# A change to a kernel

A Trainium2 kernel in raw Bass. Each change is traced through the code before it is run; then its result is given, and at the end why.

## The inputs

From the reference program:

~~~python
D_MODEL = 1024
BATCH = 1
SEQ = 128
DEPTH = 2
DEC_BATCH = 1
DEC_SEQ = 256
PAST_LEN = 128
GRID_W = 64
N_MIXERS = 2
N_HGRN_LAYERS = (DEPTH + 1) // 2
N_ATTN_LAYERS = DEPTH // 2
HGRN_HEADS = D_MODEL // 128
HGRN_DK = D_MODEL // HGRN_HEADS
HGRN_DV = D_MODEL // HGRN_HEADS
HGRN_CHUNK = 32
DIFF_HEADS = 8
DIFF_QK_DIM = D_MODEL // (2 * DIFF_HEADS)
DIFF_V_DIM = D_MODEL // DIFF_HEADS
ROPE_THETA = 10000.0
Q_BLOCK = 128
MOE_GROUPS = 4
MOE_EXPERTS_PER_GROUP = 4
MOE_N_EXPERTS = MOE_GROUPS * MOE_EXPERTS_PER_GROUP
MOE_TOP_K = 2
MOE_D_FF = D_MODEL // 2
EPS = 1e-6
kernel_name = "hybrid_hgrn2_diffattn_hmoe_diffusion_step"
~~~

The reference program's inputs, by name, type and shape:

~~~text
x_prompt: float32 [1, 128, 1024]
x_sample: float32 [1, 256, 1024]
c: float32 [1, 1024]
cache_k: float32 [1, 1, 128, 8, 2, 64]
cache_v: float32 [1, 1, 128, 8, 128]
state_hgrn: float32 [1, 1, 2, 8, 128, 128]
c_ctx: float32 [1024]
norm_g: float32 [2, 2, 1024]
w_ada: float32 [2, 1024, 6144]
b_ada: float32 [2, 6144]
hgrn_w_in: float32 [1, 1024, 5120]
hgrn_lb_logits: float32 [1, 2, 1024]
hgrn_onorm_g: float32 [1, 128]
hgrn_w_out: float32 [1, 1024, 1024]
attn_w_qkv: float32 [1, 1024, 3072]
attn_qn_g: float32 [1, 64]
attn_kn_g: float32 [1, 64]
attn_lambda: float32 [1, 4, 64]
attn_subln_g: float32 [1, 128]
attn_w_out: float32 [1, 1024, 1024]
moe_w_group: float32 [2, 1024, 4]
moe_b_group: float32 [2, 4]
moe_w_expert: float32 [2, 1024, 16]
moe_b_expert: float32 [2, 16]
moe_w_gate: float32 [2, 16, 1024, 512]
moe_w_up: float32 [2, 16, 1024, 512]
moe_w_down: float32 [2, 16, 512, 1024]
~~~

## The kernel

This version passes the check below. Parts that the changes do not touch are left out, as marked.

~~~python
from contextlib import ExitStack
import numpy as np
import concourse.bass as bass
from concourse import mybir
ALU = mybir.AluOpType
ACT = mybir.ActivationFunctionType
F32 = mybir.dt.float32
I32 = mybir.dt.int32
U8 = mybir.dt.uint8
X_AXIS = mybir.AxisListType.X
P = 128
D = 1024
KC = D // P
T = 3
TOK = T * P
HEADS = 8
LEVELS = 7
PAIRED = 5
EXPERTS = 16
GROUPS = 4
SLOTS = 64
PAIRS = EXPERTS // 2
DFF = 512
EPS = 1e-6
DQK = 64
GRID_W = 64
# ... lines 27 to 35 stand in the diff
    for name, n in (("ident", P), ("tri", P), ("iota", P), ("ones", P),
                    ("rope", 2 * 2 * DQK), ("over", 5), ("first", 4), ("base", EXPERTS), ("pad", 1)):
        CONST[name] = (at, at + n)
        at += n
    return at
N_CONST = const_layout()
def shape_constants():
# ... lines 43 to 47 left out
    put("ident", np.eye(P))
    put("tri", i[:, None] < i[None, :])
    put("iota", np.tile(i % SLOTS, (P, 1)))
    put("ones", np.ones((P, P)))
    half = DQK // 2
# ... lines 53 to 62 left out
    put("over", np.tile(np.arange(1, 6) * SLOTS, (P, 1)))
    put("first", np.tile([4, 3, 2, 1], (P, 1)))
    put("base", np.tile(np.arange(EXPERTS) * SLOTS, (P, 1)))
# ... lines 66 to 76 left out
class Chain:
    def __init__(self, eng, sem):
        self.eng, self.sem, self.n, self.turn = eng, sem, 0, 0
    def __call__(self, ins):
        self.n += 1
        ins.then_inc(self.sem, 1)
        self.eng.wait_ge(self.sem, self.turn + self.n)
def trunk(nc, a, out):
    with ExitStack() as ctx:
        def sb(name, shape, dt=F32, within=ctx):
            return within.enter_context(nc.sbuf_tensor(name, shape, dt))
        def sem(name):
            return ctx.enter_context(nc.semaphore(name))
        ring = [sb(f"ring{s}", [P, 4096]) for s in range(RING)]
        x = sb("x", [P, T, D])
        xn = sb("xn", [P, T, D])
        uT = sb("uT", [P, KC, TOK])
        gates = sb("gates", [P, 2, D])
# ... lines 95 to 111 left out
        lam = sb("lam", [P, 8])
        ssq = sb("ssq", [P, T * HEADS])
        bank = [ctx.enter_context(nc.psum_tensor(f"bank{b}", [P, 512], F32)) for b in range(8)]
        def const(name):
            return con[:, CONST[name][0]:CONST[name][1]]
        ident, tri, iota, ones = const("ident"), const("tri"), const("iota"), const("ones")
# ... lines 118 to 121 left out
            return ring[slot][:, :].rearrange("p (k f n) -> p k f n", k=KC, f=4)
        def down_rows(slot):
            return ring[slot][:, :].rearrange("p (g j n) -> p g j n", g=2, j=2)
        full = [[sem(f"full{n}_{s}") for s in range(RING)] for n in range(2)]
        used = [[sem(f"used{n}_{s}") for s in range(RING)] for n in range(2)]
# ... lines 127 to 133 stand in the diff
            mean_ready=("mean", 0, 3), o_mean=("mean", 1, 3), mean2=("mean", 2, 3),
            root=("root", 0, 3), o_root=("root", 1, 3), root2=("root", 2, 3),
            xn_ready=("xn_ready", 0, 6), xn2_ready=("xn_ready", 3, 6),
            xT_done=("xT_done", 0, 24), oT_done=("xT_done", 8, 24), xT2_done=("xT_done", 16, 24),
            uT_act=("uT_act", 0, 12), oT_act=("uT_act", 4, 12), uT2_act=("uT_act", 8, 12),
# ... lines 139 to 141 left out
            gate_mm=("gate_mm", 0, 8), gate_ready=("gate_ready", 0, 8), out_mm=("out_mm", 0, 6),
            x_updated=("x_updated", 0, 6), logit_mm=("logit_mm", 0, 1), logit_biased=("logit_biased", 0, 1),
            logit_T=("logit_T", 0, 1), group_centred=("group_centred", 0, 1), group_exp=("group_exp", 0, 1),
            expert_centred=("expert_centred", 0, 1), expert_exp=("expert_exp", 0, 1), selected=("selected", 0, 1),
            rank_mm=("rank_mm", 0, 1), h_T=("h_T", 0, 6), h_act=("h_act", 0, 3), h_dve=("h_dve", 0, 3))
# ... lines 147 to 154 stand in the diff
        def need(eng, n, name, count):
            _, before, each = signals[name]
            eng.wait_ge(S[n][name], count + before + n * each)
        hg = {k: sem(f"hg_{k}") for k in (
            "states_in", "qzz", "q_ready", "zf_ready", "zb_ready", "v_ready",
# ... lines 160 to 167 stand in the diff
        uses_before = [[5, 5, 2, 2, 5, 5], [3, 3, 3, 3, 4, 4]]
        full_before = [[80, 80, 32, 32, 272, 272], [48, 48, 48, 48, 64, 64]]
        def hgrn_memory(stack):
            def t(name, shape, dt=F32):
                return sb("hg_" + name, shape, dt, stack)
            return dict(raw=t("raw", [P, 2, 512]), s0=t("s0", [P, 2 * HEADS, P]), sout=t("sout", [P, 2 * HEADS, P]),
                        q=t("q", [P, 2, TOK]), ff=t("ff", [P, 2, TOK]), kf=t("kf", [P, 2, TOK]),
                        fb=t("fb", [P, 2, TOK]), kb=t("kb", [P, 2, TOK]), kd=t("kd", [P, TOK]),
                        qaf=t("qaf", [P, TOK]), qab=t("qab", [P, TOK]), tf=t("tf", [P, TOK]), tb=t("tb", [P, TOK]),
                        att=t("att", [P, TOK]), v=t("v", [P, 2, T, P]), kbT=t("kbT", [P, 4, P]),
                        s1=t("s1", [P, 2, P]), sg=t("sg", [P, 2, 512]))
        def attn_memory(stack):
            def t(name, shape, dt=F32):
                return sb("at_" + name, shape, dt, stack)
            return dict(raw=t("raw", [P, 2, 512]), qT=t("qT", [P, HEADS, T, P]), kT=t("kT", [P, HEADS, 4, P]),
                        v=t("v", [P, T + 1, D]))
        def moe_memory(stack):
            def t(name, shape, dt=F32):
                return sb("moe_" + name, shape, dt, stack)
            return dict(h=t("h", [P, T, D]), own=t("own", [P, T, D]), lT=t("lT", [20, TOK]), lg=t("lg", [P, T, 20]),
                        r=t("r", [P, T, EXPERTS + 2]), sel=t("sel", [P, T, EXPERTS]),
                        sel2=t("sel2", [P, 2, T, EXPERTS]), place=t("place", [P, 2, T, EXPERTS]),
# ... lines 190 to 195 stand in the diff
                        sg=t("sg", [P, 2, 256]), hh=t("hh", [P, 2, 256]), hT=t("hT", [P, 2, 2, P]),
                        oe=t("oe", [P, 2, 512]))
        mem = {}
        for key, make in (("hgrn", hgrn_memory), ("attn", attn_memory), ("moe0", moe_memory)):
            with ExitStack() as stack:
                mem[key] = make(stack)
        mem["moe1"] = mem["moe0"]
        expert_rows = [nc.dram_tensor(f"expert_rows{n}", (EXPERTS, SLOTS, D), F32, kind="Internal").ap() for n in range(2)]
        HG, AT, MOE = mem["hgrn"], mem["attn"], mem["moe0"]
        AT["sq"] = xn[:, 0, :].rearrange("p (b n) -> p b n", b=2)
        AT["kp"] = xn[:, 1, :].rearrange("p (b n) -> p b n", b=2)
        AT["ck"] = xn[:, 2, :]
        at_tmp = uT[:, :, :].rearrange("p k t -> p (k t)")
        AT["rt"] = AT["raw"][:, 0, :]
        AT["probs"] = at_tmp[:, 0:1536].rearrange("p (b c n) -> p b c n", b=2, c=2)
        AT["a"] = at_tmp[:, 1536:2304].rearrange("p (b n) -> p b n", b=2)
        AT["aT"] = at_tmp[:, 2304:3072].rearrange("p (b n) -> p b n", b=2)
# ... lines 213 to 220 left out
        def expert_passes(eng, n, before, body, after=None):
            def whole(p, base):
                before(p)
                body(0, base, True, False)
                with eng.Fori(1, PAIRS - 1) as i:
                    body(i, base + i, False, False)
                body(PAIRS - 1, base + (PAIRS - 1), False, True)
                if after is not None:
                    after(p)
            whole(0, 0)
            count = passes(eng, n)
            with eng.If(count > 1):
                with eng.Fori(1, count) as p:
                    whole(p, p * PAIRS)
            return count
        block = ctx.enter_context(nc.Block())
        @block.sync
        def _(sp):
# ... lines 239 to 253 left out
            def experts(n):
                def body(i, it, first, last):
                    for slot, (name, e) in enumerate((("moe_w_gate", 0), ("moe_w_up", 0), ("moe_w_gate", 1),
                                                      ("moe_w_up", 1), ("moe_w_down", 0), ("moe_w_down", 1))):
                        sp.wait_ge(used[n][slot], it + uses_before[n][slot])
# ... lines 259 to 287 left out
            for b in range(4):
                sp.wait_ge(used[0][b], count * PAIRS + uses_before[0][b])
                ada(1, b, b, 0)
            for b in range(2):
                sp.wait_ge(used[0][4 + b], count * PAIRS + uses_before[0][4 + b])
# ... lines 293 to 301 left out
            sp.wait_ge(S[1]["added"], count * T)
# ... lines 303 to 306 left out
        def _(pe):
            mm = nc.tensor.matmul
# ... lines 309 to 332 left out
            def gate(n, raw, which):
                for q in range(4):
                    need(pe, n, "diag", 4 * which + q + 1)
                    mm(bank[q][:, :], ones, raw[:, q % 2, :], start=True, stop=True).then_inc(S[n]["gate_mm"], 1)
# ... lines 337 to 364 left out
            def experts(n):
# ... lines 366 to 396 left out
                def full_slot(slot, it):
                    pe.wait_ge(full[n][slot], it * 16 + (full_before[n][slot] + 16))
                def gather(half, it):
                    if half == 0:
                        pe.wait_ge(s["onehot"], it + 1)
                    for k in range(4):
                        for t in range(T):
                            last = mm(bank[half][:, k * P:(k + 1) * P],
# ... lines 405 to 407 left out
                def gate_up(e, part, it):
                    slot = 2 * e + part
                    full_slot(slot, it)
                    for k in range(KC):
                        for g in range(2):
                            last = mm(bank[2 + e][64 * g:64 * g + 64, 256 * part:256 * part + 256],
                                      m["xe"][:, k, 64 * e:64 * e + 64],
                                      cols(slot)[:, k, 256 * g:256 * g + 256],
                                      start=(k == 0), stop=(k == KC - 1))
                    last.then_inc(used[n][slot], 1)
                def down(it):
                    full_slot(4, it)
                    full_slot(5, it)
                    pe.wait_ge(s["oe_ready"], it * 2)
                    for half in range(2):
                        for g in range(2):
                            for j in range(2):
                                for e in range(2):
                                    last = mm(bank[5 + 2 * half][64 * e:64 * e + 64, :],
# ... lines 427 to 429 left out
                                    if half == 1 and g == 1 and j == 1:
                                        last.then_inc(used[n][4 + e], 1)
                        if half == 0:
                            last.then_inc(s["oe_mm"], 1)
# ... lines 434 to 442 stand in the diff
                    for e in range(2):
                        for j in range(2):
                            turned = nc.tensor.transpose(
                                bank[4][:, 256 * e + j * P:256 * e + (j + 1) * P],
                                m["hh"][:, e, :].rearrange("p (c two) -> p two c", two=2)[:, j, :], ident)
                    turned.then_inc(s["hT_done"], 1)
                    if not last:
# ... lines 450 to 460 stand in the diff
            pe.wait_ge(c_ready, 1)
            raw = HG["raw"]
            modulation(0, raw, [(b, b, 0) for b in range(4)])
            to_features(0, xn, "xn_ready", T, "x")
            def proj(h, b, turn, part):
                w = head_cols(4 + b)
                if part == 0:
                    pe.wait_ge(full[0][4 + b], turn * 64 + 64)
                if part < 6:
                    f = (0, 2, 3)[part // 2]
                    to = bank[part // 2]
                    if part % 2 == 0:
                        pe.wait_ge((hg["q_ready"], hg["zf_ready"], hg["zb_ready"])[part // 2], h)
                    for k in range(4 * (part % 2), 4 * (part % 2) + 4):
                        last = mm(to[:, 0:TOK], w[:, k, f, :], uT[:, k, :], start=(k == 0), stop=(k == KC - 1))
                    if part % 2 == 1:
                        last.then_inc(hg["qzz"], 1)
                else:
                    if part == 6:
                        pe.wait_ge(hg["v_ready"], h)
                    tiles, ks = {6: ((0, 1), range(KC)), 7: ((2,), range(4)), 8: ((2,), range(4, KC))}[part]
                    for t in tiles:
                        for k in ks:
                            last = mm(bank[3][:, t * P:(t + 1) * P], uT[:, k, t * P:(t + 1) * P], w[:, k, 1, :],
                                      start=(k == 0), stop=(k == KC - 1))
                    if part == 8:
                        last.then_inc(used[0][4 + b], 1)
            def tiles3(to, lhs, rhs):
                for t in range(T):
                    last = mm(to[:, t * P:(t + 1) * P], lhs[:, t * P:(t + 1) * P], rhs[:, t * P:(t + 1) * P],
                              start=True, stop=True)
                return last
            def blocks3(to, lhs, rhs, size):
                for t in range(T):
                    for g in range(P // size):
                        here = slice(t * P + g * size, t * P + (g + 1) * size)
# ... lines 497 to 506 left out
            def scan(h, b, turn, following, before):
# ... lines 508 to 543 left out
                pe.wait_ge(hg["v_ready"], h + 1)
# ... lines 545 to 548 left out
                pe.wait_ge(hg["o_out"], h)
# ... lines 550 to 553 left out
                for t, (sf, sbk) in ((1, (HG["s0"][:, h, :], HG["s1"][:, 1, :])),
                                     (2, (HG["s1"][:, 0, :], HG["s0"][:, h + HEADS, :]))):
                    to, here = bank[7][:, t * P:(t + 1) * P], slice(t * P, (t + 1) * P)
# ... lines 557 to 603 left out
            def turn_heads(m):
                pe.wait_ge(at["normed"], m + 1)
                if m >= 2:
                    pe.wait_ge(at["qkT"], m - 1)
# ... lines 608 to 610 left out
                last.then_inc(at["turned"], 1)
            for m, slot in enumerate((4, 5, 0, 1, 2, 3)):
                pe.wait_ge(full[1][slot], 16 if slot >= 4 else 32)
                for t in range(T):
                    b = 3 * m + t
                    if b >= 2:
                        if b - 2 < 12:
                            pe.wait_ge(at["normed"], b - 1)
                        else:
                            pe.wait_ge(at["v_ready"], b - 2 - 12 + 1)
# ... lines 621 to 623 left out
                    last.then_inc(at["proj"], 1)
# ... lines 625 to 627 left out
            pe.wait_ge(at["v_ready"], 6)
            pe.wait_ge(at["qkT"], 12)
            modulation(1, raw, [(4 + b, slot, turn) for b, (slot, turn) in enumerate(
                ((4, 1), (5, 1), (0, 2), (1, 2), (2, 2), (3, 2), (4, 2), (5, 2)))])
            pe.wait_ge(at["cache_in"], 32)
# ... lines 633 to 645 left out
            def scores(u):
                h, t = units[u]
                lo, hi = key_tiles(t)
                if u >= 3:
                    pe.wait_ge(at["probs"], u - 2)
# ... lines 651 to 653 left out
                last.then_inc(at["scores"], 1)
            def turn_probs(u):
                h, t = units[u]
                lo, hi = key_tiles(t)
                pe.wait_ge(at["diff"], u + 1)
# ... lines 659 to 661 left out
                last.then_inc(at["aT"], 1)
            def attend(u):
                h, t = units[u]
                lo, hi = key_tiles(t)
                pe.wait_ge(at["aT_ready"], u + 1)
                if u >= 1:
                    pe.wait_ge(at["o_out"], u)
# ... lines 669 to 671 left out
                last.then_inc(at["av"], 1)
# ... lines 673 to 689 left out
        def _(act):
            A = nc.scalar.activation
            def squares(n, name):
                for t in range(T):
                    A(xn[:, t, :], x[:, t, :], ACT.Square, accum_out=stat[:, 0, t:t + 1]).then_inc(S[n][name], 1)
            def root(n, ready, name, count=T, row=1):
                need(act, n, ready, 1)
                A(stat[:, 2, 0:count], stat[:, row, 0:count], ACT.Sqrt).then_inc(S[n][name], 1)
            def modulate(n, done, name, banks=(0, 1, 2, 3)):
                for k in range(0, KC, 2):
                    need(act, n, done, k + 1)
                    for c, lo, hi in COND:
                        last = A(uT[:, k, lo * P:hi * P], bank[banks[k % 4]][:, lo * P:hi * P], ACT.Identity,
                                 bias=mod[:, 0, k, c:c + 1], scale=mod[:, 1, k, c:c + 1])
                    last.then_inc(S[n][name], 1)
            def raw_out(n, raw, b, to, slot, uses, turned):
                act.wait_ge(used[n][slot], uses)
                if turned is not None:
                    need(act, n, "mod_T", turned)
                A(raw[:, b, :], bank[to][:, :], ACT.Copy).then_inc(S[n]["mod_raw"], 1)
            def gate_out(n, base, banks=(0, 1, 2, 3)):
                for c in range(2):
                    for half in range(2):
                        q = 2 * c + half
                        need(act, n, "gate_mm", base + q + 1)
                        A(gates[:, c, 512 * half:512 * half + 512], bank[banks[q]][:, :], ACT.Copy)\
                            .then_inc(S[n]["gate_ready"], 1)
            def turned_out(n):
                for k in range(0, KC, 2):
                    need(act, n, "oT_done", k + 1)
                    A(uT[:, k, :], bank[k % 4][:, 0:TOK], ACT.Identity, scale=head_gain[:, n:n + 1])\
                        .then_inc(S[n]["oT_act"], 1)
            def experts(n):
                s, m = S[n], MOE
                squares(n, "squares2")
                root(n, "mean2", "root2")
                modulate(n, "xT2_done", "uT2_act")
                for q in range(0, 6, 2):
                    need(act, n, "h_T", q + 1)
                    A(permuted(q // 2, 0), bank[q % 4][:, :].rearrange("p (j q k) -> p j q k", j=4, k=KC), ACT.Copy)\
                        .then_inc(s["h_act"], 1)
                need(act, n, "group_centred", 1)
                A(m["t4"][:, 1, :, :], m["t4"][:, 0, :, :], ACT.Exp).then_inc(s["group_exp"], 1)
                need(act, n, "expert_centred", 1)
                A(m["t4"][:, 6, :, :], m["t4"][:, 5, :, :], ACT.Exp).then_inc(s["expert_exp"], 1)
# ... lines 735 to 744 stand in the diff
                        rows(it + 1)
                    act.wait_ge(s["hT_done"], it + 1)
                    A(m["hT"][:, :, :, :].rearrange("p e j n -> p (e j n)"), bank[4][:, :], ACT.Copy)\
# ... lines 748 to 769 stand in the diff
            act.dma_start(small_rows[0:32, :], a["norm_g"].rearrange("l n (k p) -> (l n k) p", p=P)).then_inc(small_in, 16)
            act.dma_start(bias_rows[:, :], a["b_ada"].rearrange("l (k p) -> (l k) p", p=P)).then_inc(small_in, 16)
            act.wait_ge(c_in, 32)
            A(c_sig[:, :, :], c_raw[:, :, :], ACT.Sigmoid).then_inc(c_sigmoid, 1)
            act.wait_ge(x_in, 32)
            squares(0, "squares")
            root(0, "mean_ready", "root")
# ... lines 777 to 780 left out
            def head_out(h, b, heads_done):
# ... lines 782 to 784 left out
                A(HG["q"][:, b, :], bank[0][:, 0:TOK], ACT.Copy).then_inc(hg["q_ready"], 1)
                act.wait_ge(hg["qzz"], h * 3 + 2)
                A(HG["ff"][:, b, :], bank[1][:, 0:TOK], ACT.Sigmoid)
                A(HG["kf"][:, b, :], bank[1][:, 0:TOK], ACT.Sigmoid, scale=-1.0).then_inc(hg["zf_ready"], 1)
                act.wait_ge(hg["qzz"], h * 3 + 3)
                A(HG["fb"][:, b, :], bank[2][:, 0:TOK], ACT.Sigmoid)
                A(HG["kb"][:, b, :], bank[2][:, 0:TOK], ACT.Sigmoid, scale=-1.0).then_inc(hg["zb_ready"], 1)
            def rest_out(h, b, turn):
                act.wait_ge(hg["kbT"], h + 1)
                A(HG["kbT"][:, :, :], bank[6][:, :], ACT.Copy).then_inc(hg["kbT_ready"], 1)
# ... lines 795 to 807 left out
            for m in range(6):
                act.wait_ge(hg["g_mm"], m + 1)
                if m >= 2:
                    act.wait_ge(hg["gated"], m - 1)
                A(HG["sg"][:, m % 2, :], bank[4 + m % 2][:, :], ACT.Silu).then_inc(hg["silu_g"], 1)
# ... lines 813 to 820 left out
            act.dma_start(AT["v"][:, T, :], a["cache_v"][0, 0].rearrange("p h d -> p (h d)")).then_inc(at["cache_in"], 16)
# ... lines 822 to 828 left out
            act.dma_start(AT["ck"], a["cache_k"][0, 0].rearrange("p h c d -> p (h c d)")).then_inc(at["cache_in"], 16)
            for b in range(18):
                act.wait_ge(at["proj"], b + 1)
                if b < 12:
                    if b >= 2:
                        act.wait_ge(at["turned"], b - 1)
                    A(AT["sq"][:, b % 2, :], bank[b % 2][:, :], ACT.Square).then_inc(at["squares"], 1)
                    act.wait_ge(at["meansq"], b + 1)
                    A(stat[:, 2, 0:8], stat[:, 1, 0:8], ACT.Sqrt).then_inc(at["root"], 1)
                else:
                    half, t = divmod(b - 12, T)
                    A(AT["v"][:, t, 512 * half:512 * half + 512], bank[b % 2][:, :], ACT.Copy).then_inc(at["v_ready"], 1)
                if 1 <= b <= 12:
                    m = b - 1
                    part, rest = divmod(m, 6)
                    half, t = divmod(rest, T)
                    act.wait_ge(at["turned"], m + 1)
                    dst = AT["qT"] if part == 0 else AT["kT"]
                    A(dst[:, 4 * half:4 * half + 4, t, :], bank[6 + m % 2][:, :].rearrange("p (j n) -> p j n", j=4),
                      ACT.Copy).then_inc(at["qkT"], 1)
            act.wait_ge(at["v_ready"], 6)
# ... lines 850 to 854 left out
            for half in range(2):
                act.wait_ge(at["ckT"], half + 1)
                A(AT["kT"][:, 4 * half:4 * half + 4, T, :], bank[6 + half][:, :].rearrange("p (j n) -> p j n", j=4),
                  ACT.Copy).then_inc(at["ckT_ready"], 1)
            gate_out(1, 0)
            act.wait_ge(at["lam_sum"], 1)
            A(lam[:, 2:4], lam[:, 0:2], ACT.Exp).then_inc(at["lam_exp"], 1)
            units = [(h, t) for h in range(HEADS) for t in range(T)]
            def turned_probs(u):
                n = P if units[u][1] == 0 else 3 * P
                act.wait_ge(at["aT"], u + 1)
                if u >= 2:
                    act.wait_ge(at["av"], u - 1)
                A(AT["aT"][:, u % 2, 0:n], bank[6][:, 0:n], ACT.Copy).then_inc(at["aT_ready"], 1)
            def head_squares(u):
                h, t = units[u]
                act.wait_ge(at["o_out"], u + 1)
                if u >= 8:
                    act.wait_ge(at["ssq"], u - 7)
                A(AT["raw"][:, u // 4 % 2, P * (u % 4):P * (u % 4 + 1)], xn[:, t, h * P:(h + 1) * P], ACT.Square,
                  accum_out=ssq[:, 8 * t + h:8 * t + h + 1]).then_inc(at["ssq"], 1)
            for u, (h, t) in enumerate(units):
                n = P if t == 0 else 3 * P
                act.wait_ge(at["negmax"], u + 1)
                if u >= 2:
                    act.wait_ge(at["diff"], u - 1)
# ... lines 881 to 884 left out
                last.then_inc(at["probs"], 1)
# ... lines 886 to 899 left out
        def _(dve):
# ... lines 901 to 912 left out
            def block_columns(n, blk, to, count):
# ... lines 914 to 917 left out
                v.tensor_tensor(adaln[:, blk, :, :], adaln[:, blk, :, :], bias, ALU.add).then_inc(S[n]["mod_cols"], 1)
# ... lines 919 to 948 left out
            def update_x(n, tmp):
                for m in range(6):
                    half, t = divmod(m, T)
                    c = 0 if t == 0 else 1
                    here = slice(512 * half, 512 * half + 512)
# ... lines 954 to 957 left out
                    v.tensor_tensor(x[:, t, here], x[:, t, here], tmp[:, m % 2, :], ALU.add).then_inc(S[n]["x_updated"], 1)
            def head_mean(n, sums):
                v.tensor_scalar(stat[:, 1, 0:24], sums, 1.0 / P, EPS, ALU.mult, ALU.add).then_inc(S[n]["o_mean"], 1)
# ... lines 961 to 976 left out
            def experts(n):
# ... lines 978 to 983 left out
                v.tensor_scalar(m["lT"][:, :], bank[4][0:20, 0:TOK], br[:, n:n + 1], None, ALU.add).then_inc(s["logit_biased"], 1)
# ... lines 985 to 1024 left out
                own(v.tensor_scalar(m["r"][:, :, 0:16], m["r"][:, :, 0:16], NOT_HERE, None, ALU.add))
                own(v.tensor_reduce(m["nf"][:, 0:1], bank[6][:, 48:64], X_AXIS, ALU.max))
                own(v.tensor_scalar(m["nf"][:, 1:6], const("over"), m["nf"][:, 0:1], None, ALU.is_lt))
                own(v.tensor_reduce(m["nf"][:, 6:7], m["nf"][:, 1:6], X_AXIS, ALU.add))
                own(v.tensor_scalar(m["nf"][:, 7:8], m["nf"][:, 6:7], 1.0, None, ALU.add))
                v.tensor_copy(m["npass"][:, :], m["nf"][:, 7:8]).then_inc(s["passes_ready"], 1)
                def onehots(pair):
                    for t in range(T):
                        rr = m["r"][:, t, bass.ds(pair * 2, 2)]
                        last = v.tensor_tensor(m["g"][:, t, :, :], iota[:, 0:SLOTS].unsqueeze(1).broadcast_to([P, 2, SLOTS]),
                                               rr.unsqueeze(2).broadcast_to([P, 2, SLOTS]), ALU.is_equal)
                    last.then_inc(s["onehot"], 1)
                def places():
                    need(dve, n, "group_exp", 1)
                    need(dve, n, "expert_exp", 1)
                    own(v.tensor_reduce(t1[:, 4, :], t4[:, 1, :, :], X_AXIS, ALU.add))
                    own(v.tensor_tensor(t4[:, 10, :, :], t4[:, 6, :, :], t4[:, 11, :, :], ALU.mult))
                    own(v.tensor_reduce(t1[:, 5, :], t4[:, 10, :, :], X_AXIS, ALU.add))
# ... lines 1043 to 1045 left out
                    for j, onehot in ((0, 7), (1, 9)):
                        for t in range(T):
                            own(v.tensor_tensor(m["sel2"][:, j, t, :].rearrange("p (g j) -> p g j", g=4),
                                                t4[:, 2, t, :].unsqueeze(2).broadcast_to([P, 4, 4]),
                                                t4[:, onehot, t, :].unsqueeze(1).broadcast_to([P, 4, 4]), ALU.mult))
                    for j in range(2):
                        own(v.tensor_tensor(m["place"][:, j, :, :], m["sel2"][:, j, :, :], m["r"][:, :, 0:16], ALU.mult))
                    own(v.tensor_reduce(m["rank"][:, :, :], m["place"][:, :, :, :], X_AXIS, ALU.add))
                    base = const("base").unsqueeze(1).broadcast_to([P, T, EXPERTS])
                    for j in range(2):
                        own(v.tensor_tensor(m["place"][:, j, :, :], m["sel2"][:, j, :, :], base, ALU.mult))
                    own(v.tensor_reduce(m["first_row"][:, :, :], m["place"][:, :, :, :], X_AXIS, ALU.add))
# ... lines 1058 to 1063 stand in the diff
                        turn[0] += 1
                        ins.then_inc(s["placed"], 1)
                        dve.wait_ge(s["placed"], p * PLACED + turn[0])
                    flat = {k: m[k][:, :, :].rearrange("p j t -> p (j t)")
                            for k in ("rank", "first_row", "pw", "here", "below", "rowf", "row", "hw")}
                    if not isinstance(p, int):
                        v.tensor_scalar(flat["rank"], flat["rank"], float(SLOTS), None, ALU.subtract)\
                            .then_inc(s["shifted"], 1)
                        dve.wait_ge(s["shifted"], p * 2)
                    then(v.tensor_scalar(flat["here"], flat["rank"], 0.0, None, ALU.is_ge))
                    then(v.tensor_scalar(flat["below"], flat["rank"], float(SLOTS), None, ALU.is_lt))
                    then(v.tensor_tensor(flat["here"], flat["here"], flat["below"], ALU.mult))
                    then(v.tensor_tensor(flat["hw"], flat["pw"], flat["here"], ALU.mult))
                    then(v.tensor_tensor(flat["rowf"], flat["rank"], flat["first_row"], ALU.add))
                    then(v.tensor_tensor(flat["rowf"], flat["rowf"], flat["here"], ALU.mult))
                    then(v.tensor_copy(flat["row"], flat["rowf"]))
                def rows(it):
                    dve.wait_ge(s["gathered"], it * 2 + 2)
                    v.tensor_copy(m["xe"][:, 4:8, :], bank[1][:, :].rearrange("p (k n) -> p k n", k=4)).then_inc(s["xe_dve"], 1)
                at_pass = [0]
                def before(p):
                    if not isinstance(p, int):
                        v.tensor_scalar(m["r"][:, :, 0:16], m["r"][:, :, 0:16], float(SLOTS), None, ALU.subtract)\
                            .then_inc(s["shifted"], 1)
                        dve.wait_ge(s["shifted"], p * 2 - 1)
                    at_pass[0] = p
                    onehots(0)
                    rows(p * PAIRS)
                def body(i, it, first, last):
                    if not last:
                        onehots(i + 1)
                    if first:
# ... lines 1096 to 1101 stand in the diff
                        v.tensor_tensor(m["hh"][:, e, :], m["sg"][:, e, :], bank[2 + e][:, 256:512], ALU.mult)\
                            .then_inc(s["h_ready"], 1)
                    if not last:
                        rows(it + 1)
# ... lines 1106 to 1119 stand in the diff
            v.tensor_tensor(cT[:, :, 0:2].rearrange("p k c -> p c k"), c_raw[:, :, :], c_sig[:, :, :], ALU.mult)\
                .then_inc(c_ready, 1)
            own(v.memset(HG["att"][:, :], 0.0))
            dve.wait_ge(small_T, 1)
            own(v.tensor_copy(small[:, :], bank[4][:, 0:32]))
            own(v.tensor_copy(bias_col[:, :], bank[4][:, 32:128]))
            mean(0, "squares", "mean_ready")
            normalise(0, "root", "xn_ready")
# ... lines 1128 to 1133 left out
            def take(src, m):
                mask = masks[:, m, :].unsqueeze(1).broadcast_to([P, T, P])
                return v.copy_predicated(HG["att"][:, :].rearrange("p (t n) -> p t n", t=T), mask,
                                         src[:, 0:TOK].rearrange("p (t n) -> p t n", t=T))
            def scan(h, b, turn, before):
# ... lines 1139 to 1142 left out
                v.tensor_copy(HG["v"][:, b, :, :], bank[3][:, 0:TOK].rearrange("p (t n) -> p t n", t=T)).then_inc(hg["v_ready"], 1)
                dve.wait_ge(hg["zf_ready"], h + 1)
                v.tensor_tensor(qaf[:, :], q, ff, ALU.mult).then_inc(hg["qa_f"], 1)
                sizes = [TOK >> n for n in range(LEVELS + 1)]
# ... lines 1147 to 1151 left out
                if before is not None:
# ... lines 1153 to 1187 left out
                v.scalar_tensor_tensor(HG["s1"][:, 1, :], HG["s0"][:, h + HEADS, :], HG["tb"][:, 380:381],
                                       bank[6][:, 3 * P:4 * P], ALU.mult, ALU.add).then_inc(hg["states"], 1)
                dve.wait_ge(hg["o_done"], h + 1)
                v.tensor_copy(xn[:, :, bass.ds(h * P, P)], bank[7][:, 0:TOK].rearrange("p (t n) -> p t n", t=T))\
                    .then_inc(hg["o_out"], 1)
# ... lines 1193 to 1201 left out
            dve.wait_ge(hg["o_out"], 8)
# ... lines 1203 to 1205 left out
            for m in range(6):
                half, t = divmod(m, T)
                here = xn[:, t, 512 * half:512 * half + 512]
                dve.wait_ge(hg["silu_g"], m + 1)
                v.tensor_tensor(here, here, HG["sg"][:, m % 2, :], ALU.mult).then_inc(hg["gated"], 1)
# ... lines 1211 to 1230 left out
            v.tensor_reduce(lam[:, 0:2], lt, X_AXIS, ALU.add).then_inc(at["lam_sum"], 1)
# ... lines 1232 to 1235 left out
            for b in range(12):
                part, rest = divmod(b, 6)
# ... lines 1238 to 1240 left out
                dve.wait_ge(at["squares"], b + 1)
                own(v.tensor_reduce(stat[:, 0, 0:groups], by_group(sq), X_AXIS, ALU.add))
                v.tensor_scalar(stat[:, 1, 0:groups], stat[:, 0, 0:groups], 1.0 / DQK, EPS, ALU.mult, ALU.add)\
                    .then_inc(at["meansq"], 1)
                dve.wait_ge(at["root"], b + 1)
# ... lines 1246 to 1264 left out
                last.then_inc(at["normed"], 1)
# ... lines 1266 to 1269 left out
            dve.wait_ge(at["lam_exp"], 1)
# ... lines 1271 to 1273 left out
            def maxima(u):
                n = P if units[u][1] == 0 else 3 * P
                e = 4 * (u % 2)
                dve.wait_ge(at["scores"], u + 1)
# ... lines 1278 to 1280 left out
                v.tensor_scalar(stat[:, 0, e:e + 2], stat[:, 2, e:e + 2], -DQK ** -0.5, None, ALU.mult)\
                    .then_inc(at["negmax"], 1)
            def difference(u):
                n = P if units[u][1] == 0 else 3 * P
                e = 4 * (u % 2)
                probs = AT["probs"][:, u % 2, :, 0:n]
                dve.wait_ge(at["probs"], u + 1)
                if u >= 2:
                    dve.wait_ge(at["o_out"], u - 1)
# ... lines 1290 to 1292 left out
                if u >= 2:
                    dve.wait_ge(at["aT"], u - 1)
                v.scalar_tensor_tensor(AT["a"][:, u % 2, 0:n], probs[:, 1, :], stat[:, 2, 18 + e:19 + e], probs[:, 0, :],
                                       ALU.mult, ALU.add).then_inc(at["diff"], 1)
            def attended(u):
                h, t = units[u]
                e = 4 * (u % 2)
                dve.wait_ge(at["av"], u + 1)
                v.tensor_scalar(xn[:, t, h * P:(h + 1) * P], bank[7][:, 0:P], stat[:, 2, 16 + e:17 + e], None,
                                ALU.mult).then_inc(at["o_out"], 1)
# ... lines 1303 to 1312 left out
            dve.wait_ge(at["o_out"], len(units))
            dve.wait_ge(at["ssq"], len(units))
# ... lines 1315 to 1324 left out
        def _(pool):
            g = nc.gpsimd
            def scan(h, b):
# ... lines 1328 to 1330 left out
                g.tensor_tensor(HG["kd"][:, :], HG["kf"][:, b, :], kb, ALU.add).then_inc(hg["kd"], 1)
                g.tensor_tensor(HG["qab"][:, :], q, fb, ALU.mult).then_inc(hg["qa_b"], 1)
                tot, lo = fb, 0
                for n in range(LEVELS):
                    half, blocks = 1 << n, TOK >> (n + 1)
# ... lines 1336 to 1344 left out
                    g.tensor_tensor(qv[:, :, 0, :], qv[:, :, 0, :],
                                    pair[:, :, 1].unsqueeze(2).broadcast_to([P, blocks, half]), ALU.mult)
                    g.tensor_tensor(kv[:, :, 1, :], kv[:, :, 1, :],
                                    pair[:, :, 0].unsqueeze(2).broadcast_to([P, blocks, half]), ALU.mult)\
# ... lines 1349 to 1361 left out
            for i in range(4):
                scan(i * 2, 0)
                scan(i * 2 + 1, 1)
            def experts(n):
# ... lines 1366 to 1372 stand in the diff
                        for j, to in ((0, m["own"]), (1, xn)):
# ... lines 1374 to 1379 stand in the diff
                    with pool.Fori(1, count) as p:
                        collect(p)
            meet(pool, 0)
            experts(0)
# ... lines 1384 to 1390 left out
_OUTS = [("y_prompt", (1, P, D)), ("y_sample", (1, 2 * P, D)), ("new_k", (1, 1, P, HEADS, 2, DQK)),
         ("new_v", (1, 1, P, HEADS, P)), ("new_state", (1, 1, 2, HEADS, P, P))]
def kernel(**inputs):
# ... lines 1394 to 1402 left out
    for name, value in data.items():
        v = _np.ascontiguousarray(value)
        arrays[f"in_{name}"] = v
        aps[name] = nc.dram_tensor(f"in_{name}", v.shape, _mybir.dt.from_np(v.dtype), kind="ExternalInput").ap()
    for name, shape in _OUTS:
        outs[name] = nc.dram_tensor(f"out_{name}", shape, _mybir.dt.float32, kind="ExternalOutput").ap()
# ... lines 1409 to 1411 left out
~~~

## The check

Each version is built for the chip and then run in the instruction-level simulator with its race detector on. The run must end, and the outputs must be finite and agree with the reference within bounds. A version can fail by a data race, a semaphore race, a deadlock, NaN or inf, wrong values, a read of memory that it has not written, or a refusal by the build. The simulator fills memory that was never written with NaN and refuses most reads of bytes that still belong to an earlier tile. The race detector takes semaphore waits and drains, with what follows from them, as order. Queue order serves between TensorE's matmuls and transposes, except in the row-tile case below; on another engine it does not order a compute instruction's write after an earlier compute instruction's read, whatever the distance. It also counts as data races, when nothing orders them, two engines on one PSUM bank and 32-partition quadrant, reads included; two matmuls from different row tiles of one tiling mode into one bank and quadrant; and two Pool instructions in which different Q7 cores both read or both write the same 16 partitions, the cores being counted from each operand's start partition. A wait on an engine's compute instruction covers its earlier compute instructions. Most reads of SBUF or PSUM bytes last written under another tensor's name are refused, padding included.

## Change 1, to the kernel above

~~~diff
--- before.py
+++ after.py
@@ -27,9 +27,13 @@
 LAYER_IDX = 1
 LAM_INIT = 0.8 - 0.6 * float(np.exp(-0.3 * LAYER_IDX))
 NOT_HERE = 1000.0
-PLACED = 7 + 2 * T
+ROWS_PLACED, LAST_WEIGHTED = 7, 8
+PLACED = LAST_WEIGHTED + 4 * T
+LAST_MM = 1 + T
+WRITES = PAIRS - 1
 RING = 6
 COND = [(0, 0, 1), (1, 1, 3)]
+LAST_BANKS = [(6, 4), (2, 3), (0, 1)]
 CONST = {}
 def const_layout():
     at = 0
@@ -127,7 +131,7 @@
         own_dve = [sem(f"own_dve{n}") for n in range(2)]
         phase = sem("phase")
         x_in, mask_in, small_in, c_in, late_in = sem("x_in"), sem("mask_in"), sem("small_in"), sem("c_in"), sem("late_in")
-        c_ready, c_sigmoid, zeroed = sem("c_ready"), sem("c_sigmoid"), sem("zeroed")
+        c_ready, c_sigmoid = sem("c_ready"), sem("c_sigmoid")
         small_T = sem("small_T")
         signals = dict(
             squares=("squares", 0, 6), squares2=("squares", 3, 6),
@@ -147,8 +151,8 @@
         shared = {name: sem(name) for name in sorted({v[0] for v in signals.values()})}
         S = [{k: sem(f"{k}{n}") for k in (
             "passes_ready", "onehot", "oe_mm", "shifted", "gathered", "xe_act", "xe_dve", "silu",
-            "h_ready", "hT_done", "hT_ready", "oe_ready", "oe_out", "all_out", "rows0", "rows1", "rows2",
-            "scaled", "placed", "added",
+            "h_ready", "hT_done", "hT_ready", "oe_ready", "oe_out", "rows0", "rows1", "rows2",
+            "placed", "row_added", "added", "wc_ready", "last_mm",
         )} for n in range(2)]
         for n in range(2):
             S[n].update({name: shared[v[0]] for name, v in signals.items()})
@@ -160,8 +164,8 @@
             "totals", "kd", "qa_f", "qa_b", "lev_f", "lev_b", "free_f", "free_b", "att", "kbT", "kbT_ready", "state_mm",
             "states", "o_done", "o_out", "silu_g", "g_mm", "gated", "state_out")}
         at = {k: sem(f"at_{k}") for k in (
-            "cache_in", "proj", "squares", "meansq", "root", "normed", "turned", "qkT", "v_ready", "k_stage",
-            "scores", "negmax", "probs", "diff", "aT", "aT_ready", "av", "o_out", "ssq", "lam_sum", "lam_exp", "lam",
+            "cache_in", "proj", "squares", "meansq", "root", "normed", "turned", "qkT", "v_ready",
+            "scores", "negmax", "probs", "diff", "aT", "aT_ready", "av", "o_out", "ssq", "lam_sum", "lam_exp",
             "ckT", "ckT_ready", "o_ready", "out")}
         y_out = sem("y_out")
         LATE = 16 * 13
@@ -190,6 +194,7 @@
                         rank=t("rank", [P, 2, T]), first_row=t("first_row", [P, 2, T]), pw=t("pw", [P, 2, T]),
                         here=t("here", [P, 2, T]), below=t("below", [P, 2, T]), rowf=t("rowf", [P, 2, T]),
                         row=t("row", [P, 2, T], I32), hw=t("hw", [P, 2, T]), flag=t("flag", [P, 2]),
+                        last_w=t("last_w", [P, 2, T, 2]), gw=t("gw", [P, T, 2, SLOTS]), wc=t("wc", [P, TOK]),
                         t4=t("t4", [P, 12, T, 4]), t16=t("t16", [P, T, 4, 4]), t1=t("t1", [P, 8, T]),
                         npass=t("npass", [P, 1], I32), nf=t("nf", [P, 8]),
                         g=t("g", [P, T, 2, SLOTS]), xe=t("xe", [P, KC, P]),
@@ -434,9 +439,15 @@
                 def body(i, it, first, last):
                     pe.wait_ge(s["xe_act"], it + 1)
                     pe.wait_ge(s["xe_dve"], it + 1)
-                    for e in range(2):
-                        for part in range(2):
-                            gate_up(e, part, it)
+                    gate_up(0, 0, it)
+                    gate_up(0, 1, it)
+                    if last:
+                        pe.wait_ge(s["placed"], at_pass[0] * PLACED + LAST_WEIGHTED)
+                        for t in range(T):
+                            turned = nc.tensor.transpose(bank[0][:, t * P:(t + 1) * P], m["gw"][:, t, :, :], ident)
+                        turned.then_inc(s["last_mm"], 1)
+                    gate_up(1, 0, it)
+                    gate_up(1, 1, it)
                     if not last:
                         gather(0, it + 1)
                     pe.wait_ge(s["h_ready"], it * 2 + 2)
@@ -450,11 +461,21 @@
                         gather(1, it + 1)
                     pe.wait_ge(s["hT_ready"], it + 1)
                     down(it)
+                at_pass = [0]
                 def before(p):
+                    at_pass[0] = p
                     base = p * PAIRS
                     gather(0, base)
                     gather(1, base)
-                expert_passes(pe, n, before, body)
+                def after(p):
+                    pe.wait_ge(s["wc_ready"], p + 1)
+                    pe.wait_ge(s["oe_ready"], p * (2 * PAIRS) + 2 * PAIRS)
+                    for t in range(T):
+                        for half in range(2):
+                            mine = mm(bank[LAST_BANKS[t][half]][:, :], m["wc"][:, t * P:(t + 1) * P], m["oe"][:, half, :],
+                                      start=True, stop=True)
+                        mine.then_inc(s["last_mm"], 1)
+                expert_passes(pe, n, before, body, after)
             pe.wait_ge(small_in, 48)
             nc.tensor.transpose(bank[4][:, 0:32], small_rows[:, :], ident[0:32, 0:32])
             nc.tensor.transpose(bank[4][:, 32:128], bias_rows[:, :], ident[0:96, 0:96]).then_inc(small_T, 1)
@@ -735,10 +756,16 @@
                 def rows(it):
                     act.wait_ge(s["gathered"], it * 2 + 1)
                     A(m["xe"][:, 0:4, :], bank[0][:, :], ACT.Copy).then_inc(s["xe_act"], 1)
+                at_pass = [0]
                 def before(p):
+                    at_pass[0] = p
                     rows(p * PAIRS)
                 def body(i, it, first, last):
+                    written = at_pass[0] * WRITES + i
                     for e in range(2):
+                        if last and e == 1:
+                            act.wait_ge(s["last_mm"], at_pass[0] * LAST_MM + 1)
+                            A(m["wc"][:, :], bank[0][:, 0:TOK], ACT.Copy).then_inc(s["wc_ready"], 1)
                         act.wait_ge(used[n][2 * e + 1], it + (uses_before[n][2 * e + 1] + 1))
                         A(m["sg"][:, e, :], bank[2 + e][:, 0:256], ACT.Silu).then_inc(s["silu"], 1)
                     if not last:
@@ -748,22 +775,16 @@
                         .then_inc(s["hT_ready"], 1)
                     act.wait_ge(s["oe_mm"], it + 1)
                     if not isinstance(it, int) or it > 0:
-                        act.wait_ge(s["oe_out"], it * 16)
+                        act.wait_ge(s["oe_out"], written * 16)
                     A(m["oe"][:, 0, :], bank[5][:, :], ACT.Copy).then_inc(s["oe_ready"], 1)
                     for slot in (4, 5):
                         act.wait_ge(used[n][slot], it + (uses_before[n][slot] + 1))
                     A(m["oe"][:, 1, :], bank[7][:, :], ACT.Copy).then_inc(s["oe_ready"], 1)
-                    act.wait_ge(s["oe_ready"], it * 2 + 2)
-                    act.dma_start(expert_rows[n][bass.ds(i * 2, 2), :, :],
-                                  m["oe"][:, :, :].rearrange("p b n -> p (b n)")).then_inc(s["oe_out"], 16)
-                def after(p):
-                    act.wait_ge(s["oe_out"], p * (16 * PAIRS) + 16 * PAIRS)
-                    A(m["flag"][:, 0:1], ones[:, 0:1], ACT.Copy).then_inc(s["all_out"], 1)
-                    for t in range(T):
-                        act.wait_ge((s["rows0"], s["rows1"], s["rows2"])[t], p * 32 + 32)
-                        A(m["own"][:, t, :], m["own"][:, t, :], ACT.Copy, scale=m["hw"][:, 0, t:t + 1])\
-                            .then_inc(s["scaled"], 1)
-                expert_passes(act, n, before, body, after)
+                    if not last:
+                        act.wait_ge(s["oe_ready"], it * 2 + 2)
+                        act.dma_start(expert_rows[n][bass.ds(i * 2, 2), :, :],
+                                      m["oe"][:, :, :].rearrange("p b n -> p (b n)")).then_inc(s["oe_out"], 16)
+                expert_passes(act, n, before, body)
             act.dma_start(c_raw[:, 0, :], a["c_ctx"].rearrange("(p k) -> p k", k=KC)).then_inc(c_in, 16)
             act.dma_start(c_raw[:, 1, :], a["c"][0].rearrange("(p k) -> p k", k=KC)).then_inc(c_in, 16)
             act.dma_start(con[:, :], a["const_f"]).then_inc(small_in, 16)
@@ -1058,6 +1079,9 @@
                     for j, onehot in ((0, 7), (1, 9)):
                         own(v.tensor_tensor(t4[:, 3, :, :], t4[:, 10, :, :], t4[:, onehot, :, :], ALU.mult))
                         own(v.tensor_reduce(m["pw"][:, j, :], t4[:, 3, :, :], X_AXIS, ALU.add))
+                        own(v.tensor_tensor(m["last_w"][:, j, :, :], m["sel2"][:, j, :, EXPERTS - 2:EXPERTS],
+                                            m["pw"][:, j, :].unsqueeze(2).broadcast_to([P, T, 2]), ALU.mult))
+                    own(v.tensor_tensor(m["last_w"][:, 0, :, :], m["last_w"][:, 0, :, :], m["last_w"][:, 1, :, :], ALU.add))
                 def rows_of_pass(p):
                     turn = [0]
                     def then(ins):
@@ -1096,6 +1120,13 @@
                         if isinstance(it, int):
                             places()
                         rows_of_pass(at_pass[0])
+                    if last:
+                        dve.wait_ge(s["onehot"], it + 1)
+                        for t in range(T):
+                            weighted = v.tensor_tensor(m["gw"][:, t, :, :], m["g"][:, t, :, :],
+                                                       m["last_w"][:, 0, t, :].unsqueeze(2).broadcast_to([P, 2, SLOTS]),
+                                                       ALU.mult)
+                        weighted.then_inc(s["placed"], 1)
                     for e in range(2):
                         dve.wait_ge(used[n][2 * e + 1], it + (uses_before[n][2 * e + 1] + 1))
                         dve.wait_ge(s["silu"], it * 2 + (e + 1))
@@ -1106,14 +1137,25 @@
                 def after(p):
                     for t in range(T):
                         c = 0 if t == 0 else 1
-                        other = xn[:, t, :]
-                        dve.wait_ge(s["scaled"], p * T + (t + 1))
-                        v.scalar_tensor_tensor(other, other, m["hw"][:, 1, t:t + 1], m["own"][:, t, :],
-                                               ALU.mult, ALU.add).then_inc(s["placed"], 1)
-                        dve.wait_ge(s["placed"], p * PLACED + (8 + 2 * t))
+                        own_row, other = m["own"][:, t, :], xn[:, t, :]
+                        dve.wait_ge((s["rows0"], s["rows1"], s["rows2"])[t], p * 32 + 32)
+                        v.tensor_scalar(own_row, own_row, m["hw"][:, 0, t:t + 1], None, ALU.mult).then_inc(s["placed"], 1)
+                        dve.wait_ge(s["placed"], p * PLACED + (LAST_WEIGHTED + 3 * t + 1))
+                        v.scalar_tensor_tensor(other, other, m["hw"][:, 1, t:t + 1], own_row, ALU.mult, ALU.add)\
+                            .then_inc(s["placed"], 1)
+                        dve.wait_ge(s["placed"], p * PLACED + (LAST_WEIGHTED + 3 * t + 2))
                         v.tensor_tensor(other, other, gates[:, c, :], ALU.mult).then_inc(s["placed"], 1)
-                        dve.wait_ge(s["placed"], p * PLACED + (9 + 2 * t))
-                        v.tensor_tensor(x[:, t, :], x[:, t, :], other, ALU.add).then_inc(s["added"], 1)
+                    for t in range(T):
+                        c = 0 if t == 0 else 1
+                        dve.wait_ge(s["last_mm"], p * LAST_MM + (t + 2))
+                        for half in range(2):
+                            here = slice(512 * half, 512 * half + 512)
+                            gated = v.tensor_tensor(m["own"][:, t, here], bank[LAST_BANKS[t][half]][:, :], gates[:, c, here],
+                                                    ALU.mult)
+                        gated.then_inc(s["placed"], 1)
+                        dve.wait_ge(s["placed"], p * PLACED + (LAST_WEIGHTED + 3 * T + t + 1))
+                        dve.wait_ge(s["row_added"], p * T + (t + 1))
+                        v.tensor_tensor(x[:, t, :], x[:, t, :], m["own"][:, t, :], ALU.add).then_inc(s["added"], 1)
                 expert_passes(dve, n, before, body, after)
             own(v.memset(cT[:, :, :], 0.0))
             dve.wait_ge(c_sigmoid, 1)
@@ -1366,7 +1408,7 @@
                 s, m = S[n], MOE
                 table = expert_rows[n].rearrange("e c d -> (e c) d")
                 def collect(p):
-                    pool.wait_ge(s["all_out"], p + 1)
+                    pool.wait_ge(s["oe_out"], p * (16 * WRITES) + 16 * WRITES)
                     g.tensor_tensor(m["flag"][:, 1:2], ones[:, 0:1], ones[:, 0:1], ALU.mult)
                     pool.drain()
                     for t in range(T):
@@ -1374,6 +1416,9 @@
                             g.indirect_dma_start(to[:, t, :], None, table,
                                                  bass.IndirectOffsetOnAxis(ap=m["row"][:, j, t:t + 1], axis=0))\
                                 .then_inc((s["rows0"], s["rows1"], s["rows2"])[t], 16)
+                    for t in range(T):
+                        pool.wait_ge(s["placed"], p * PLACED + (LAST_WEIGHTED + 3 * t + 3))
+                        g.tensor_tensor(x[:, t, :], x[:, t, :], xn[:, t, :], ALU.add).then_inc(s["row_added"], 1)
                 collect(0)
                 count = passes(pool, n)
                 with pool.If(count > 1):
~~~

### Trace

1. The hunks in order.
   - Constants: `PLACED` = 8 + 4·3 = 20, `LAST_MM` = 4, `WRITES` = 7, and `LAST_BANKS` = (6,4),(2,3),(0,1).
   - Semaphores: `zeroed`, `all_out`, `scaled`, `k_stage` and `lam` go. `row_added`, `wc_ready` and `last_mm` come.
   - Memory: `last_w`, `gw` and `wc` are added to the MoE tiles.
   - PE: on the last pair, three transposes of `gw` into bank 0. The new `after` runs six matmuls.
   - ACT: copies bank 0 to `wc`, waits on `oe_out` with `written * 16`, and stores `expert_rows` only `if not last`. Its `after` goes.
   - DVE: computes `last_w` and `gw`. A rewritten `after` scales the gathered rows and adds the last pair's product from PSUM.
   - Pool: waits on `oe_out` instead of `all_out`, and adds `xn` to `x`.

2. `placed` counts. `rows_of_pass` has seven `then` calls, giving 7, and `weighted` makes 8 = `LAST_WEIGHTED`. The first loop of `after` adds three per tile: the values reach 11, 14 and 17. The waits are 8+3t+1 and 8+3t+2 on DVE, and 8+3t+3 on Pool. The second loop adds one per tile, reaching 18, 19 and 20, with wait 17+t+1. The total is 20 = `PLACED`, and pass 1 begins at 20. All increments come from DVE, so the numbers agree.

3. `last_mm` counts. The transposes add 1, then each tile adds 1, total 4. ACT waits for 4p+1 and DVE for 4p+t+2, which is 2, 3 and 4 in pass 0. `wc_ready` is 1 per pass, and PE waits for p+1. `row_added` is 3 per pass, matching `p * T + (t + 1)`. These close.

4. `oe_out` counts. Pass 0 stores at i = 0..6, giving 112. At i=3 ACT waits for 48, and at i=7 for 112, before overwriting `oe`. Pass 1 at i=0 has it=8 and written=7, so it waits for 112; at i=7, written=14, wait 224. Pool waits for 112 in pass 0. Each wait names every issued store, so a mixture of DMA completions cannot satisfy it early.

5. Can the last pair deadlock? PE waits for `placed` 8 between the gate/up of expert 0 and that of expert 1. DVE reaches `weighted` after its own `onehot` count of 8 and needs nothing from pair 7's gate/up matmuls. ACT handles e=0, then waits for `last_mm` 1, whose transposes need only that DVE step. PE then continues to e=1, and `h_ready` follows. No cycle appears.

6. Bank conflicts.
   - Bank 0 before the transposes was read by ACT's `rows`; `xe_act` is waited on. Its `wc` reader is covered by `wc_ready`.
   - Bank 1's reader is covered by `xe_dve`.
   - Banks 2 and 3 are read by ACT's Silu and DVE's product. PE waits for `h_ready`, and DVE waited for `silu`.
   - Bank 4 is read into `hT`, covered by `hT_ready` before `down`.
   - Bank 6 was read by DVE for `nf` before the later onehots.
   - In pass 1, `gather(0, ...)` waits for the next `onehot`, which comes after DVE's after-loop has read banks 0 and 1. The instruction order makes that signal cover the reads.

7. Operands of the new matmul. `gw` is token by (2 experts × 64 slots). Its transpose is slot by token with 128 partitions, matching `oe`'s 64e+slot partitions. Each output is 512 fp32 columns, one full bank. Both `oe_ready` increments of pair 7 are included in 16. The next ACT overwrite of `oe` waits for a later `oe_mm`, after these matmuls. The DVE products have one PSUM input and an SBUF output, and Pool touches only SBUF. `last_w` is produced with `own` waits, `sel2` is already complete, and `gw` reads `last_w[:, 0]` after it sums both choices.

8. Removed waits. Does Pool still see completed `row` values? The last stored DMA follows ACT's `hT` and `oe` work, which follows `h_ready` on DVE, issued after `rows_of_pass`. `row` is therefore complete. DVE waits for both gathers, p·32+32, before scaling `own`. The `x` add by Pool precedes DVE's add through `row_added`, and within a pass `own` is reused only after its prior reader's `placed`. These accesses are ordered.

9. Which rows does the gather read now? The writer is `act.dma_start(expert_rows[n][bass.ds(i * 2, 2), :, :], ...)` under `if not last`. It covers i=0 as experts 0,1, i=3 as 6,7 and i=6 as 12,13. At i=7 nothing is stored. Experts 14 and 15 occupy flat rows 14·64 = 896 through 1023. No printed line writes them, in either pass or either layer's tensor.

10. Are those rows excluded from the indices? `base` is still `np.arange(EXPERTS) * SLOTS`, including 896 and 960. `first_row` sums `sel2 * base` over all 16 experts. `here` tests only rank ≥ 0 and rank < 64, and `rowf` = (rank + first_row)·here. A token at slot 5 of expert 14 gets row 901 and here 1. `pw` is not cleared for the last pair: the added lines read it into `last_w` and leave it intact, so `hw` stays nonzero. The left-out lines there are unchanged, and they served a version that needed all 16 experts through this path.

11. Run that token. Pool's indirect DMA fetches row 901 of `expert_rows0`, an Internal tensor whose row was never written, so it holds NaN. The data enters `own` or `xn`; DVE multiplies it by `hw`, then `gates`, and it is added to `x`. Even a zero weight would not clean a NaN. With 384 tokens making two choices over 16 experts, the mean is 48 choices per expert, so some choice of 14 or 15 is practically certain. The Trainium skill does not say what fresh DRAM holds; the stated simulator fill decides it. If the fill were zero, the separate last-pair product would restore the right sum.

12. Space grows by 48 + 1536 + 1536 = 3120 bytes per partition in the MoE memory. The total cannot be formed from the printed lines.

13. Weighing: counters, banks and reuse close. The fault met on every schedule is the gather of the unstored rows of experts 14 and 15. The access stays in bounds of the DRAM tensor, so it is expected to surface as NaN in the gathered rows and in `x`, with a refused unwritten read as the near alternative.

Verdict before the run: it produces NaN or inf (chance of passing: 8 in 100).

### Result

The version produced NaN or inf.

~~~text
NonfiniteError: expert_rows0 has 18432 nan elements, 14.0625% of the runs that the gather moves
~~~

## Trying a fix

Steps 9 to 11 found this. The 18432 NaN elements of `expert_rows0` are 18 rows of `D` = 1024, 14.0625% of one 128-row gather. A repair must clear `here` for choices of experts 14 and 15, because clearing `pw` alone leaves their `row` unwritten.

~~~diff
--- before.py
+++ after.py
@@ -1072,4 +1072,6 @@
                     for j in range(2):
                         own(v.tensor_tensor(m["place"][:, j, :, :], m["sel2"][:, j, :, :], m["r"][:, :, 0:16], ALU.mult))
+                    own(v.tensor_scalar(m["place"][:, :, :, EXPERTS - 2:EXPERTS], m["sel2"][:, :, :, EXPERTS - 2:EXPERTS],
+                                        NOT_HERE, None, ALU.mult))
                     own(v.tensor_reduce(m["rank"][:, :, :], m["place"][:, :, :, :], X_AXIS, ALU.add))
                     base = const("base").unsqueeze(1).broadcast_to([P, T, EXPERTS])
~~~

A choice of expert 14 or 15 now has `rank` 1000, still at least 680 after five shifts of 64, so `here`, `hw` and `row` are 0 and the gather reads written row 0. `last_w` and `gw` use `sel2`, `pw` and `r`, which stay intact. `own` orders the new instruction and takes one more count; `placed` and memory do not change. The remaining risk is a fault in the new PSUM path that the NaN hid, which the recount of waits makes unlikely. Chance of passing: 80 in 100.

The patched version passed the check.

The pass confirms the cure: choices of experts 14 and 15 index stored row 0 with weight 0, while `gw` still carries their weight through the matmul; the patched version was not run on a chip. It gives up no part of the change and adds one DVE instruction with its `own` wait. `expert_rows` keeps two expert blocks that are neither stored nor gathered, and no other printed place needs mending. The value 1000 for `rank` rests on `sel2` being 1 at the chosen expert and 0 elsewhere, and the factors of `sel2` are computed in left-out lines. The try says that a repair must clear `here`, which is too strict: pointing `row` at any stored row and clearing `hw` for these choices, with `last_w` kept, would also do.

## Why change 1 failed

The rule comes from the code and the stated NaN fill: a row that a gather moves must have been stored, whatever weight it then gets. In the kernel before the change all eight pairs were stored, and `all_out` followed ACT's wait for 128 in pass 0, so all 1024 rows were written before the gather. A chip would be harmed too, unless those rows happened to hold zeros: whatever they hold would enter `x` with the nonzero `hw`, beside the separate product.

The trace in hindsight. Steps 9 to 11 decided it. Step 11 took the contents of the unwritten rows from the stated simulator fill, and step 13 left a refused unwritten read as an alternative; the run reported NaN, found at the gather. Step 10 rested partly on left-out lines around `pw`. The patched version leaves `pw` alone and clears `here` through `rank`, which sets both `row` and `hw` to 0. The counts of `placed`, `last_mm` and `oe_out` in steps 2 to 4 stay unchanged in the patched version, and its pass agrees with them.

To carry over. When a change stops storing part of a table that a later indirect gather reads, check that the indices and the weights of the removed rows change with it, not only the semaphore count of the stores.
